# A change to a kernel

A Trainium2 kernel in raw Bass. Each change is traced through the code before it is run; then its result is given, and at the end why.

## The inputs

From the reference program:

~~~python
D_MODEL = 2048
BATCH = 1
SEQ = 256
DEPTH = 1
CHUNK = 64
Q_BLOCK = 128
FOX_HEADS = 8
FOX_HEAD_DIM = 128
DIFF_HEADS = 8
DIFF_QK_DIM = 64
DIFF_HEAD_DIM = 2 * DIFF_QK_DIM
ROPE_DIM = DIFF_QK_DIM // 4
ROPE_THETA = 500000.0
D_FF = 5504
CONV_WIDTH = 3
EPS = 1e-6
NEG_INF = -1e30
FOX_W = FOX_HEADS * FOX_HEAD_DIM
DIFF_W = DIFF_HEADS * DIFF_HEAD_DIM
MIX_W = FOX_W + DIFF_W
IN_COLS = 3 * FOX_W + FOX_HEADS + 3 * DIFF_W
kernel_name = "hybrid_fox_diffattn_convffn"
_drawn_inputs = setup_inputs
def setup_inputs(seed: int = 0) -> dict:
    key = jax.random.key(seed)
    ks = jax.random.split(key, 20)
    f32 = jnp.float32
    nrm = lambda k, shape, s: jax.random.normal(k, shape, f32) * s
    gain = lambda k, shape: 1.0 + 0.02 * jax.random.normal(k, shape, f32)
    return {
        "x": jax.random.normal(ks[0], (BATCH, SEQ, D_MODEL), f32),
        "norm1_g": gain(ks[1], (DEPTH, D_MODEL)),
        "w_in": nrm(ks[2], (DEPTH, D_MODEL, IN_COLS), D_MODEL ** -0.5),
        "b_forget": 3.0 + 0.5 * jax.random.normal(ks[3], (DEPTH, FOX_HEADS), f32),
        "fox_q_g": gain(ks[4], (DEPTH, FOX_HEAD_DIM)),
        "fox_k_g": gain(ks[5], (DEPTH, FOX_HEAD_DIM)),
        "diff_q_g": gain(ks[6], (DEPTH, DIFF_QK_DIM)),
        "diff_k_g": gain(ks[7], (DEPTH, DIFF_QK_DIM)),
        "lam_q1": nrm(ks[8], (DEPTH, DIFF_QK_DIM), 0.1),
        "lam_k1": nrm(ks[9], (DEPTH, DIFF_QK_DIM), 0.1),
        "lam_q2": nrm(ks[10], (DEPTH, DIFF_QK_DIM), 0.1),
        "lam_k2": nrm(ks[11], (DEPTH, DIFF_QK_DIM), 0.1),
        "diff_subln_g": gain(ks[12], (DEPTH, DIFF_HEAD_DIM)),
        "w_out": nrm(ks[13], (DEPTH, MIX_W, D_MODEL), MIX_W ** -0.5),
        "norm2_g": gain(ks[14], (DEPTH, D_MODEL)),
        "w_up": nrm(ks[15], (DEPTH, D_MODEL, 2 * D_FF), D_MODEL ** -0.5),
        "conv_w": nrm(ks[16], (DEPTH, CONV_WIDTH, 2 * D_FF), CONV_WIDTH ** -0.5),
        "conv_b": nrm(ks[17], (DEPTH, 2 * D_FF), 0.02),
        "w_down": nrm(ks[18], (DEPTH, D_FF, D_MODEL), D_FF ** -0.5),
    }
def setup_inputs(seed=0):
    import zlib
    import numpy as np
    out = dict(_drawn_inputs(seed))
    spreads = {}
    factors = {'norm1_g': 2.754,
     'fox_q_g': 8.0,
     'fox_k_g': 8.0,
     'diff_q_g': 4.749,
     'diff_k_g': 5.14,
     'lam_k1': 8.0,
     'lam_q2': 8.0,
     'diff_subln_g': 5.8,
     'norm2_g': 4.179,
     'conv_b': 4.385}
    for name, (base, spread) in spreads.items():
        noise = np.random.default_rng([zlib.crc32(name.encode()), seed]).standard_normal(out[name].shape)
        drawn = base * np.exp(spread * noise) if base else spread * noise
        out[name] = __import__('jax').numpy.asarray(drawn.astype(out[name].dtype))
    for name, factor in factors.items():
        out[name] = (out[name] * factor).astype(out[name].dtype)
    return out
~~~

## The kernel

This version passes the check below. Parts that the changes do not touch are left out, as marked.

~~~python
from contextlib import ExitStack
import numpy as np
import concourse.bass as bass
from concourse import mybir
F32 = mybir.dt.float32
F32R = mybir.dt.float32r
ALU = mybir.AluOpType
ACT = mybir.ActivationFunctionType
AX_X = mybir.AxisListType.X
P = 128
S, D, F = 256, 2048, 5504
H = 8
HD = 128
HEADS = 2 * H
M = S // P
KT = D // P
FT = F // P
QKV = 3 * HD
CHUNK, ROPE_HALF, DQK = 64, 8, 64
EPS = 1e-6
NEG = -1e30
LAMBDA_INIT = 0.2
RING = 4
# ... lines 24 to 30 stand in the diff
FULL = FT // BATCH
LAST = FT - FULL * BATCH
# ... lines 33 to 40 left out
BLOCK = 512
HALF = BLOCK // 2
OUT_BLOCKS = D // BLOCK
TILES = BLOCK // P
BLOCKS = [(m, blk) for blk in range(2) for m in range(M)]
SROW = P + S
TW = 8 * 4 * ROPE_HALF
C_TRIG, C_ID, C_DM, C_FM, C_END = np.cumsum([0, 8 * ROPE_HALF, P, SROW, SROW]).tolist()
# ... lines 49 to 52 left out
B_T, B_S, B_O = 4, 5, 7
UP_BANKS = [[0, 1, 2, 3], [4, 5, 6, 7]]
PAIR = [(h, b) for b in range(3) for h in (0, 1)] + [(0, 3)] + [(h, c - h) for c in range(4, 8) for h in (0, 1)] + [(1, 7)]
# ... lines 56 to 72 stand in the diff
        def sem(name):
            return ctx.enter_context(nc.semaphore(name))
        ps = ctx.enter_context(nc.psum_tensor("ps", [P, 8 * 512], F32))
        raw = sb("raw", RING * PW)
        w_hi = sb("w_hi", RING * PW, F32R)
        w_lo = sb("w_lo", RING * PW, F32R)
# ... lines 79 to 88 left out
        xs = sb("xs", KT * 2 * S, F32R, stack=up_in)
        with ExitStack() as att:
            def sa(name, cols, dt=F32, parts=P):
                return sb(name, cols, dt, parts, att)
            with ExitStack() as early:
                raw_ahead = sb("raw_ahead", AHEAD * W0, stack=early)
            mixed = sa("mixed", KT * 2 * S, F32R)
# ... lines 96 to 117 left out
            r1 = sa("r1", M)
# ... lines 119 to 123 left out
            sg = sa("sg", 1)
            with ExitStack() as early:
                xtok = sb("xtok", M * D, stack=early)
            cbc = sa("cbc", H * S)
            s_sb = sa("s_sb", 2 * SROW)
# ... lines 129 to 135 stand in the diff
        a_s = sb("a_s", RING * 2 * S, F32R, stack=hidden)
        ut, utT = [sb(n, M * 2 * UW, stack=hidden) for n in ("ut", "utT")]
# ... lines 138 to 148 left out
        w_first, hi_first, lo_first = sem("w_first"), sem("hi_first"), sem("lo_first")
        chunk_ready, fox_landed, fox_ready = sem("chunk_ready"), sem("fox_landed"), sem("fox_ready")
        r1_in, r1_ln, r1_guess, r1_sq, r1_half = [sem("r1_" + n) for n in ("in", "ln", "guess", "sq", "half")]
        rstd_in, rstd_ln, rstd_guess, rstd_sq = [sem("rstd_" + n) for n in ("in", "ln", "guess", "sq")]
        ors_in, ors_ln, ors_guess, ors_sq, ors_half = [sem("ors_" + n) for n in ("in", "ln", "guess", "sq", "half")]
        r2_in, r2_ln, r2_guess, r2_sq, r2_half = [sem("r2_" + n) for n in ("in", "ln", "guess", "sq", "half")]
        xhi_ready, xs_ready = sem("xhi_ready"), sem("xs_ready")
        xsum_done, xsum_added = sem("xsum_done"), sem("xsum_added")
        r1_ready, eps_ready = sem("r1_ready"), sem("eps_ready")
        hi_ready, split_done, piece_used = sem("hi_ready"), sem("split_done"), sem("piece_used")
# ... lines 159 to 163 left out
        p_turned, p_stored, p_landed, p_copied = sem("p_turned"), sem("p_stored"), sem("p_landed"), sem("p_copied")
        tp_done, qkT_ready, s_done = sem("tp_done"), sem("qkT_ready"), sem("s_done")
# ... lines 166 to 172 stand in the diff
        z_abs, z_ln = sem("z_abs"), sem("z_ln")
        head_bias, z_raw = sem("head_bias"), sem("z_raw")
# ... lines 175 to 182 left out
        def bank(b, lo=0, n=512):
            return ps[:, b * 512 + lo:b * 512 + lo + n]
        def f32(ap):
            return ap.bitcast(F32)
        def slot(t, s, n=PW, at=0):
            return t[:, s * PW + at:s * PW + at + n]
# ... lines 189 to 198 left out
        def tile(t, i, n=S, width=S, at=0):
            return t[:, bass.ds(i * width + at, n)]
        def weave(ap):
# ... lines 202 to 207 stand in the diff
            return ap.rearrange("p (j k) -> p k j", k=2)
        def down_bank(o, m, blk):
# ... lines 210 to 216 left out
        def x1_block(o, m, blk, at=0, n=BLOCK):
# ... lines 218 to 220 left out
        ident = const[:, C_ID:C_ID + P]
        block = ctx.enter_context(nc.Block())
        @block.sync
        def _(sp):
# ... lines 225 to 244 left out
            def in_pieces(i):
                for b in range(RING):
                    sp.wait_ge(split_done, i * RING + (b - RING + 1))
                    sp.dma_start(slot(raw, b, W1), win_d[bass.ds(i * (RING * P) + (b - 8) * P, P), :]
                                 ).then_inc(raw_landed[b], 16)
            def load_piece(g):
                sp.wait_ge(split_done, g - RING + 1)
                if g < IN_PIECES:
                    sp.dma_start(slot(raw, g % RING, W1), win_d[(g - 8) * P:(g - 7) * P, :]).then_inc(raw_landed[g % RING], 16)
# ... lines 254 to 256 left out
            def store_p(f):
                sp.wait_ge(p_turned, bounced(f))
                if f > P0:
                    sp.wait_ge(p_landed, 64 * bounced(f - 1))
                sp.dma_start(p_d, pdT[:]).then_inc(p_stored, 16)
            def read_p(f):
                sp.wait_ge(p_stored, 16 * bounced(f))
                if P0 < f <= H + 1:
                    sp.wait_ge(p_copied, bounced(f - 1))
                if f > H + 1:
                    sp.wait_ge(pv_done, f - 1)
# ... lines 268 to 273 stand in the diff
                    sp.wait_ge(xs_ready, KT)
                sp.dma_start(xT[:, c * PW:(c + 1) * PW], xtok_d[m][:, k * PW:(k + 1) * PW]).then_inc(x_again, 16)
            sp.dma_start(const[:, 0:C_EARLY], const_d[:, 0:C_EARLY]).then_inc(const_landed, 16)
            with sp.Fori(4, 2 * P0 + 2) as i:
                in_pieces(i)
            for f in range(P0, HEADS):
                for b in range(8):
# ... lines 281 to 289 stand in the diff
                        read_p(f)
# ... lines 291 to 301 left out
            def rest_pieces(first, stop, w):
                with sp.Fori(first // RING, stop // RING) as i:
                    for b in range(RING):
                        sp.wait_ge(split_done, i * RING + (b - RING + 1))
# ... lines 306 to 310 left out
            for g in range(ALL_PIECES // RING * RING, ALL_PIECES):
                sp.wait_ge(split_done, g - RING + 1)
# ... lines 313 to 326 left out
        def _(pe):
            def mm3_tokens(p, W, kt, s, k2):
                wh, wl = weave(slot(w_hi, s, W, k2 * W)), weave(slot(w_lo, s, W, k2 * W))
                for m in range(M):
                    o = bank(2 * p + m, 0, W)
                    xh = xs[:, kt * 2 * S + m * P:kt * 2 * S + (m + 1) * P]
                    xl = xs[:, kt * 2 * S + S + m * P:kt * 2 * S + S + (m + 1) * P]
# ... lines 334 to 346 left out
            def scores(f, kind):
                pe.wait_ge(qkT_ready, f)
                rows = [slice(0, P)] if kind == "fox" else [slice(c * DQK, (c + 1) * DQK) for c in range(2)]
                for qb in range(M):
                    for c, r in enumerate(rows):
                        w = (qb + 1) * P
                        last = pe.matmul(bank(B_S + c, qb * P, w), qkT[r, qb * P:(qb + 1) * P], qkT[r, S:S + w], start=True,
                                         stop=True, skip_group_check=True)
                last.then_inc(s_done, 1)
            def prob_transposes(f, kind):
                pe.wait_ge(p_ready, f)
                src = s_sb if kind == "fox" else pd
# ... lines 359 to 375 stand in the diff
                pe.matmul(bank(B_O, P, P), pT[:, P:S], v[0], start=False, stop=False, skip_group_check=True)
                pe.matmul(bank(B_O, P, P), pT[:, S:SROW], v[1], start=False, stop=True,
# ... lines 378 to 394 stand in the diff
                    last = pe.transpose(ps[0:H, B_T * 512 + m * P:B_T * 512 + (m + 1) * P],
                                        z[:, 5 * M * H + m * H:5 * M * H + (m + 1) * H], ident)
                last.then_inc(c_turned, 1)
            def attention_steps(f, p, kind, b, at):
                if b == at.get("turn"):
                    transposes(f, p, kind)
                if b == at["scores"]:
                    scores(f, kind)
# ... lines 403 to 409 stand in the diff
                    pe.wait_ge(evac_done, f * 4 - 4)
                for k2 in range(2):
                    last = mm3_tokens(par, QKV, 2 * b + k2, b % RING, k2)
                last.then_inc(piece_used, 1)
            def frame(f, par, kind, at=None, trail=False, forget=False, spill=False):
                for b in range(8):
                    projection(f, par, b)
                    if trail and b == TRAIL_AT["values"]:
# ... lines 418 to 425 stand in the diff
            pe.wait_ge(ones_set, 1)
# ... lines 427 to 438 stand in the diff
                last.then_inc(piece_used, 1)
            for b in range(8):
# ... lines 441 to 448 left out
                if b == 6:
                    pe.wait_ge(rowmax_done, 1)
                    scores(2, "diff")
                    prob_transposes(1, "diff")
                if b == 7:
# ... lines 454 to 472 stand in the diff
            frame(H + 2, 0, "fox", BLOCK_AT, spill=True)
            with pe.Fori(H // 2 + 1, H - 1) as i:
                frame(i * 2 + 1, 1, "fox", BLOCK_AT, spill=True)
                frame(i * 2 + 2, 0, "fox", BLOCK_AT, spill=True)
            frame(HEADS - 1, 1, "fox", BLOCK_AT, spill=True)
            def out_piece(blk, b):
                g = 8 * blk + b
                pe.wait_ge(split_done, OUT0 + g + 1)
                if b == 0 and blk < 2:
                    pe.wait_ge(evac_done, 4 * (HEADS - 1 + blk))
                for k2 in range(2):
                    kt = 2 * b + k2
                    if blk == 0 and kt >= KT - 2:
                        pe.wait_ge(mixlo_done, kt + 1)
                    wh, wl = [weave(slot(w, g % RING, BLOCK, k2 * BLOCK)) for w in (w_hi, w_lo)]
                    for m in range(M):
                        xh, xl = [tile(mixed, kt, P, 2 * S, m * S + h * P) for h in range(2)]
                        o = bank(2 * blk + m)
                        pe.matmul(o, xh, wh, start=(kt == 0), stop=False, skip_group_check=True)
                        pe.matmul(o, xh, wl, start=False, stop=False, skip_group_check=True)
                        last = pe.matmul(o, xl, wh, start=False, stop=(kt == KT - 1), skip_group_check=True)
# ... lines 494 to 504 stand in the diff
            def up_piece(nb, k, banks, w):
                pe.wait_ge(split_done, nb * KT + (UP0 + k + 1))
                for m in range(M):
                    xh, xl = [xs[:, k * 2 * S + m * S + h * P:k * 2 * S + m * S + (h + 1) * P] for h in range(2)]
                    for gv in range(2):
                        o = bank(banks[2 * m + gv], 0, w)
                        wh, wl = [weave(slot(t, k % RING, w, gv * w)) for t in (w_hi, w_lo)]
# ... lines 512 to 570 left out
        def _(act):
# ... lines 572 to 606 left out
            def move_qk(f, c):
# ... lines 608 to 610 left out
                src = qnT[32 * i:32 * (i + 1), :].rearrange("p (m n j t) -> p m n j t", m=M, n=2, j=4)[:, :, :, jj]
# ... lines 612 to 615 left out
            def exps(f, kind):
                act.wait_ge(negmax_done, f)
                for c in range(1 if kind == "fox" else 2):
                    for qb in range(2):
                        lo, n = c * SROW + qb * P, P * (1 + qb)
# ... lines 621 to 624 left out
            def copy_pT(f, unscaled=False):
                act.wait_ge(pt_done, pe_turned(f))
                if unscaled:
                    act.wait_ge(r1_ready, 1)
                    act.activation(pT[:, 0:S], bank(B_T, 0, S), ACT.Copy, scale=r1[:, 0:1])
# ... lines 630 to 647 stand in the diff
                    last = act.activation(osq[:, m * P:(m + 1) * P], bank(B_O, m * P, P), ACT.Square,
                                          accum_out=oss[:, m:m + 1])
                last.then_inc(osq_done, 1)
            def out_guess(f):
                guess_rsqrt(org[:], oms[:], ors_in, ors_ln, ors_guess, f)
            def attention_steps(f, kind, b, at):
                if b == at.get("turn"):
                    copy_qkT(f, kind)
                if b == at["scores"]:
                    exps(f, kind)
# ... lines 658 to 671 stand in the diff
                        act.activation(z[:, m * H:(m + 1) * H], z[:, m * H:(m + 1) * H], ACT.Copy,
                                       scale=r1[:, m:m + 1]).then_inc(z_evac, 1)
# ... lines 674 to 684 left out
            def frame(f, par, kind, next_kind, at=None, trail=False, last=False, forget=False, blocks=False, spill=False):
                for b in range(8):
                    if b == 7:
                        evacuate(f * 8 + 8, par, par)
                        if next_kind == "diff" or blocks:
                            head_norm(f + 1, next_kind)
# ... lines 691 to 696 stand in the diff
                        for c in range(*MOVES.get(b, (0, 0))):
                            move_qk(f, c)
                        if b == at["scores"]:
# ... lines 700 to 707 stand in the diff
                        forget_steps(b)
            def first_pair(g):
                h, b = PAIR[g]
                if g < HALVED:
                    half = (W1 if h else W0) // 2
                    for k in range(2):
# ... lines 714 to 719 left out
                        act.activation(slot(w_hi, g, half, k * half), slot(raw, g, half, k * half),
                                       ACT.Copy).then_inc(hi_ready if k else hi_first, 1)
# ... lines 722 to 728 left out
                act.activation(slot(w_hi, g % RING, w), first_raw(g, w), ACT.Copy).then_inc(hi_ready, 1)
# ... lines 730 to 747 left out
            for b in range(8):
                if b == 7:
                    exps(2, "diff")
# ... lines 751 to 761 left out
                    exps(1, "diff")
                    copy_qkT(2, "diff")
                if b == 6:
                    copy_pT(1, unscaled=True)
                if b == 7:
                    head_norm(3, "diff")
            for b in range(8):
# ... lines 769 to 790 stand in the diff
            frame(H + 1, 1, "fox", "fox", DIFF_AT, trail=True)
            frame(H + 2, 0, "fox", "fox", BLOCK_AT, blocks=True, spill=True)
            with act.Fori(H // 2 + 1, H - 1) as i:
                frame(i * 2 + 1, 1, "fox", "fox", BLOCK_AT, blocks=True, spill=True)
# ... lines 795 to 801 left out
            def move_x1(blk, c):
# ... lines 803 to 807 left out
                src = turned_block(blk)[32 * i:32 * (i + 1), :]
                src = src.rearrange("p (m n j t) -> p m n j t", m=M, n=TILES, j=4)[:, :, :, jj]
                dst = x1f[32 * jj:32 * (jj + 1), :].rearrange("p (n m t) -> p m n t", n=TILES, m=M)[:, :, :, 32 * i:32 * (i + 1)]
                act.activation(dst, src, ACT.Copy).then_inc(x1_moved, 1)
            def x1_hi(n):
                act.wait_ge(x1_moved, (n // TILES + 1) * 16)
                act.activation(part(tile(xs, n, 2 * S, 2 * S), 0), by_half(tile(x1f, n % TILES)), ACT.Copy,
                               scale=tile(vec, n, 1, 1, V_G2)).then_inc(x1hi_done, 1)
# ... lines 816 to 824 left out
            def out_split(g):
# ... lines 826 to 836 stand in the diff
                    x1_steps(blk - 1, b)
            def evacuate_up(pb, m, par, w):
                act.wait_ge(piece_used, pb * KT + (UP0 + KT))
                if not (isinstance(pb, int) and pb == 0):
                    act.wait_ge(u_turned, pb * 2)
                for gv in range(2):
                    at = (2 * m + gv) * w
                    act.activation(ut[:, at:at + w], bank(UP_BANKS[par][2 * m + gv], 0, w), ACT.Copy,
                                   scale=r2[:, m:m + 1]).then_inc(u_evac, 1)
            def move_up(pb, c, par, w):
# ... lines 847 to 853 left out
                src = utT[32 * i:32 * (i + 1), 0:2 * n * P].rearrange("p (m n j t) -> p m n j t", m=M, n=n, j=4)[:, :, :, jj]
                dst = uT[32 * jj:32 * (jj + 1), par * 2 * BATCH * UB:(par * 2 * BATCH + n) * UB].rearrange("p (n q) -> p n q", q=UB)
                dst = dst[:, :, 2:UB].rearrange("p n (m t) -> p m n t", m=M)[:, :, :, 32 * i:32 * (i + 1)]
                act.activation(dst, src, ACT.Copy).then_inc(u_moved, 1)
            def conv_tap2(pb, t, gate, par, tiles):
# ... lines 859 to 862 left out
                act.activation(conv_half(y2_t, t % 2, gate), pre_conv(par, t if gate else tiles + t, 2), ACT.Identity,
                               scale=tile(conv, i, 1, 8, off + 2), bias=tile(conv, i, 1, 8, off + 3)
# ... lines 865 to 946 left out
        def _(dve):
# ... lines 948 to 1027 left out
            def normalise(f, kind, first=False):
# ... lines 1029 to 1043 left out
                dve.scalar_tensor_tensor(out=rll[:], in0=lsum[:, 0:2], scalar=lams[:, 1:2], in1=rl[:, 2:4], op0=ALU.mult,
                                         op1=ALU.mult).then_inc(lrecip_done, 1)
                dve.wait_ge(lrecip_done, f)
                for qb in range(2):
                    lo, w = qb * P, P * (1 + qb)
# ... lines 1049 to 1052 left out
            def turn_p(f, kind):
                src = s_sb[:, 0:SROW] if kind == "fox" else pd[:]
                dve.wait_ge(p_ready, f)
                if not (isinstance(f, int) and f == P0):
                    dve.wait_ge(p_stored, f * 16 - 16 * P0)
                dve.transpose(pdT[:].rearrange("p (j s t) -> p j s t", j=4, s=3),
                              src.rearrange("p (s j t) -> p j s t", j=4, s=3)).then_inc(p_turned, 1)
            def out_stats(f):
                dve.wait_ge(osq_done, f)
                dve.scalar_tensor_tensor(out=oms[:], in0=oss[:], scalar=1.0 / HD, in1=tile(le, f % 2, M, M), op0=ALU.mult,
                                         op1=ALU.add).then_inc(ors_in, 1)
            def norm_o(f):
                newton(ors[:], oms[:], org[:], onm[:], ors_guess, f, ors_sq, ors_half, ors_done)
                dve.wait_ge(ors_done, f)
# ... lines 1067 to 1081 stand in the diff
                    dve.wait_ge(cbc_landed, 16)
                    dve.wait_ge(cq_landed, 16)
                for qb in range(2):
                    lo, w = qb * P, P * (1 + qb)
# ... lines 1086 to 1089 left out
                last.then_inc(head_bias, H + 1 if first else 1)
            def z_part(i):
                return z[:, i * M * H:(i + 1) * M * H]
            def before_split(f, kind, b, at, trail=False, p_blocks=False):
                if b == at["scores"]:
                    row_maxima(f, kind)
                if b == at["scores"] + 1:
# ... lines 1097 to 1113 stand in the diff
                                  None, ALU.mult)
                dve.scalar_tensor_tensor(out=qsc[:], in0=vec[:, V_DQ:V_DQ + 1], scalar=float(DQK) ** 0.5,
                                         in1=vec[:, V_DK:V_DK + 1], op0=ALU.mult, op1=ALU.mult).then_inc(gains_ready, 1)
                dve.tensor_scalar(sg[:], vec[:, V_SG:V_SG + 1], 1.0 - LAMBDA_INIT, None, ALU.mult)
# ... lines 1118 to 1122 left out
            def mean_square_x():
# ... lines 1124 to 1126 left out
                dve.tensor_scalar(rms_in[:], rms_in[:], 1.0 / D, EPS, ALU.mult, ALU.add).then_inc(r1_in, 1)
                dve.wait_ge(r1_in, 1)
                dve.tensor_scalar(eps_q[:], rms_in[:], DQK * EPS, None, ALU.mult).then_inc(eps_ready, 1)
            def rms_x():
                newton(r1[:], rms_in[:], r1g[:], nt1[:], r1_guess, 1, r1_sq, r1_half, r1_ready)
            def lam():
                dve.wait_ge(lam_exp, 1)
                dve.tensor_tensor(lams[:, 0:1], lams[:, 3:4], lams[:, 2:3], ALU.subtract).then_inc(par_step, 1)
# ... lines 1135 to 1144 left out
            def forget_log():
                dve.wait_ge(z_ln, 1)
                dve.tensor_tensor(z_part(5), z_part(4), z_part(0), ALU.subtract).then_inc(nlf_ready, 1)
# ... lines 1148 to 1158 left out
            def frame(f, p, kind, next_kind, at=None, trail=False, last=False, forget=False, turn=False, spill=False,
                      p_blocks=True):
                for b in range(8):
                    before_split(f, kind, b, at, trail, p_blocks)
                    if b == 7:
                        norm_stats(f + 1, next_kind)
                        if p_blocks and at is BLOCK_AT:
                            turn_p(f, kind)
                        norm_apply(f + 1, 1 - p, next_kind)
                    if forget and b == FORGET_AT["log"]:
                        forget_log()
# ... lines 1170 to 1175 stand in the diff
                    if forget:
                        forget_steps(b)
            def first_pair(g):
# ... lines 1179 to 1181 left out
                if g < HALVED:
                    half = (W1 if h else W0) // 2
                    for k in range(2):
                        if h == 0:
                            x_lo(2 * b + k)
                        dve.wait_ge(hi_ready if k else hi_first, g + 1)
                        dve.tensor_tensor(slot(w_lo, g, half, k * half), slot(raw, g, half, k * half),
                                          f32(slot(w_hi, g, half, k * half)),
                                          ALU.subtract).then_inc(split_done if k else lo_first, 1)
# ... lines 1191 to 1195 left out
                dve.wait_ge(hi_ready, g + 1)
                dve.tensor_tensor(slot(w_lo, g % RING, w), first_raw(g, w), f32(slot(w_hi, g % RING, w)),
                                  ALU.subtract).then_inc(split_done, 1)
# ... lines 1199 to 1214 left out
            for b in range(8):
                if b == 3:
                    row_maxima(1, "diff")
                if b == 5:
                    normalise(1, "diff", first=True)
                if b == 6:
                    dve.wait_ge(p_ready, 1)
                    row_maxima(2, "diff")
# ... lines 1223 to 1228 stand in the diff
                    norm_apply(2, 1, "diff")
                if b == 2:
                    lam()
                if b == 7:
# ... lines 1233 to 1247 stand in the diff
                if b == 0:
# ... lines 1249 to 1257 stand in the diff
            frame(H + 2, 1, "fox", "fox", BLOCK_AT, turn=True, spill=True)
# ... lines 1259 to 1265 stand in the diff
                    dve.wait_ge(x_again, 64)
                for m in range(M):
                    x1 = x1_block(0, m, blk)
                    dve.tensor_tensor(x1, bank(2 * blk + m), x1, ALU.add).then_inc(x1_done, 1)
# ... lines 1270 to 1275 left out
            def x1_lo(n):
                dve.wait_ge(x1hi_done, n + 1)
                xst = tile(xs, n, 2 * S, 2 * S)
                dve.scalar_tensor_tensor(out=part(xst, 1), in0=by_half(tile(x1f, n % TILES)), scalar=tile(vec, n, 1, 1, V_G2),
                                         in1=part(f32(xst), 0), op0=ALU.mult,
                                         op1=ALU.subtract).then_inc(h2_ready, 1)
# ... lines 1282 to 1287 left out
            def out_split(g):
                split_lo(OUT0 + g, g % RING)
# ... lines 1290 to 1296 stand in the diff
                for b in range(8):
# ... lines 1298 to 1307 left out
            def conv_taps(pb, t, gate, par, tiles):
# ... lines 1309 to 1311 left out
                dve.scalar_tensor_tensor(out=y1, in0=pre_conv(par, n, 1), scalar=tile(conv, i, 1, 8, c + 1),
                                         in1=y1, op0=ALU.mult, op1=ALU.add).then_inc(g_y1 if gate else v_y1, 1)
# ... lines 1314 to 1316 left out
                dve.scalar_tensor_tensor(out=y, in0=pre_conv(par, n, 0), scalar=tile(conv, i, 1, 8, c),
                                         in1=y1, op0=ALU.mult, op1=ALU.add).then_inc(g_y if gate else v_y, 1)
# ... lines 1319 to 1481 left out
    turn = 2 * ROPE_HALF
# ... lines 1483 to 1492 left out
    return dict(xT=f(xT), xtok=f(np.asarray(x)[0].reshape(M, P, D)), w0=f(head(0)), win=f(win), wrest=f(np.concatenate([wo, up, down])), const=f(const),
                row=f(row), vec=f(cw))
# ... lines 1495 to 1504 left out
~~~

## The check

Each version is built for the chip and then run in the instruction-level simulator with its race detector on. The run must end, and the outputs must be finite and agree with the reference within bounds. A version can fail by a data race, a semaphore race, a deadlock, NaN or inf, wrong values, a read of memory that it has not written, or a refusal by the build. The simulator fills memory that was never written with NaN and refuses most reads of bytes that still belong to an earlier tile.

## Change 1, to the kernel above

~~~diff
--- before.py
+++ after.py
@@ -24,7 +24,7 @@
 PW = 1024
 W0 = 2 * (QKV + H)
 W1 = 2 * QKV
-WARM_UP = 11
+WARM_UP = 7
 XW = 2 * S
 IN_PIECES = 8 * HEADS
 BATCH = 4
@@ -56,17 +56,19 @@
 X_BEFORE = (2, 4, 6, 7, 9, 11, 13)
 HALVED, AHEAD = 4, 8
 PAIR_END0 = PAIR.index((0, 7)) + 1
-P0, P_STOP = 4, HEADS - 1
+P0, P_STOP = 2, HEADS
 BLOCK_AT = dict(scores=5)
 MOVES = {1: (0, 5), 2: (5, 16)}
 DIFF_AT = dict(turn=2, scores=3)
-TRAIL_AT = dict(values=2, sums=2, norm=2, turn=4, hi=5, lo=6)
+TRAIL_AT = dict(copy=1, values=4, sums=4, stats=5, guess=6, norm=6, mix=5)
 CONV_TAIL = {11 + 3 * t: (FULL - 1, t, BATCH) for t in range(BATCH)} | {28 + 3 * t: (FULL, t, LAST) for t in range(LAST)}
 FORGET_AT = dict(scale=0, logits=0, exp=1, log=2, turn=3)
 OUT_AT = dict(turn=1, scores=2, probs=4, values=5)
+LAST_BLOCK_VALUES = 4
 def hybrid_layer_kernel(nc, xT_d, xtok_d, w0_d, win_d, wrest_d, const_d, row_d, vec_d, out_d):
     c_d = nc.dram_tensor("c_scratch", (H, S), F32, kind="Internal").ap()
     p_d = nc.dram_tensor("p_scratch", (P, SROW), F32, kind="Internal").ap()
+    o_d = nc.dram_tensor("o_scratch", (P, S), F32, kind="Internal").ap()
     with ExitStack() as ctx:
         def sb(name, cols, dt=F32, parts=P, stack=ctx):
             return stack.enter_context(nc.sbuf_tensor(name, [parts, cols], dt))
@@ -129,7 +131,7 @@
             pd, pdT, p_read = [sa(n, SROW) for n in ("pd", "pdT", "p_read")]
             pT = sa("pT", SROW)
             osq = sa("osq", S)
-            on = sa("on", S)
+            on, onT, o_read = [sa(n, S) for n in ("on", "onT", "o_read")]
             qkT = sa("qkT", 512)
             qnT = sa("qnT", 512)
         a_all = sb("a_all", FT * S, stack=hidden)
@@ -166,7 +168,8 @@
         rowmax_done, negmax_done, exp_done = sem("rowmax_done"), sem("negmax_done"), sem("exp_done")
         recip_done, lrecip_done, map2_done, p_ready = sem("recip_done"), sem("lrecip_done"), sem("map2_done"), sem("p_ready")
         pt_done, pT_ready, pv_done = sem("pt_done"), sem("pT_ready"), sem("pv_done")
-        osq_done, oturn_done, ors_done, onorm_done = sem("osq_done"), sem("oturn_done"), sem("ors_done"), sem("onorm_done")
+        osq_done, ors_done, onorm_done = sem("osq_done"), sem("ors_done"), sem("onorm_done")
+        o_turned, o_stored, o_landed = sem("o_turned"), sem("o_stored"), sem("o_landed")
         mixhi_done, mixlo_done = sem("mixhi_done"), sem("mixlo_done")
         par_step, lam_sums, lam_exp, lam_ready = sem("par_step"), sem("lam_sums"), sem("lam_exp"), sem("lam_ready")
         z_step, z_exp, nlf_ready, c_turned, c_ready = sem("z_step"), sem("z_exp"), sem("nlf_ready"), sem("c_turned"), sem("c_ready")
@@ -202,6 +205,10 @@
             return ap.rearrange("p (k q) -> p q k", k=2)
         def part(t, h):
             return t.rearrange("p (k h j) -> p h k j", k=2, h=2)[:, h]
+        def by_blocks(t, h):
+            return t.rearrange("p (k h i t) -> p h k i t", k=2, h=2, i=4)[:, h]
+        def landed_o():
+            return o_read[:].rearrange("p (i m t) -> p m i t", i=4, m=M)
         def by_half(ap):
             return ap.rearrange("p (k j) -> p k j", k=2)
         def by_parity(ap):
@@ -268,6 +275,18 @@
                 for j in range(4):
                     src = p_d[:, j * 3 * 32:(j + 1) * 3 * 32].rearrange("(i r) c -> r i c", i=4)
                     sp.dma_start(p_read[32 * j:32 * (j + 1), :].rearrange("r (i c) -> r i c", i=4), src).then_inc(p_landed, 16)
+            def store_o(f):
+                sp.wait_ge(o_turned, f)
+                if f > 1:
+                    sp.wait_ge(o_landed, 64 * (f - 1))
+                sp.dma_start(o_d, onT[:]).then_inc(o_stored, 16)
+            def read_o(f):
+                sp.wait_ge(o_stored, 16 * f)
+                if f > 1:
+                    sp.wait_ge(mixlo_done, f - 1)
+                for j in range(4):
+                    src = o_d[:, j * 64:(j + 1) * 64].rearrange("(i r) c -> r i c", i=4)
+                    sp.dma_start(o_read[32 * j:32 * (j + 1), :].rearrange("r (i c) -> r i c", i=4), src).then_inc(o_landed, 16)
             def load_x_again(c):
                 m, k = divmod(c, 2)
                 if c == 0:
@@ -281,9 +300,26 @@
                     load_piece(8 * (f + 1) + b)
                     if H + 2 <= f < H + 6 and b == 1:
                         load_x_again(f - (H + 2))
-                    if f <= H + 1 and b == 3:
+                    if f == 2 and b == 7:
+                        store_p(2)
+                    if f == 3:
+                        if b == 1:
+                            read_p(2)
+                        if b == 3:
+                            store_o(1)
+                        if b == 4:
+                            store_p(3)
+                        if b == 5:
+                            read_o(1)
+                        if b == 6:
+                            read_p(3)
+                    if 4 <= f <= H + 2 and b == 0:
+                        store_o(f - 2)
+                    if 4 <= f <= H + 2 and b == 2:
+                        read_o(f - 2)
+                    if 4 <= f <= H + 1 and b == 3:
                         store_p(f)
-                    if f <= H + 1 and b == 5:
+                    if 4 <= f <= H + 1 and b == 5:
                         read_p(f)
                     if H + 1 < f < P_STOP and b == 6:
                         store_p(f)
@@ -359,17 +395,17 @@
                 for i in range(3):
                     last = pe.transpose(bank(B_T, i * P, P), src[:, i * P:(i + 1) * P], ident)
                 last.then_inc(pt_done, 1)
-            def values(f, p, kind, first=False):
+            def values(f, p, kind, first=False, o=B_O):
                 if isinstance(f, int) and P0 <= f <= H:
                     pe.wait_ge(p_copied, bounced(f))
                 else:
                     pe.wait_ge(pT_ready, pe_turned(f))
-                if not first:
-                    pe.wait_ge(mixlo_done, f - 1)
+                if kind == "diff" and not first:
+                    pe.wait_ge(onorm_done, f - 1)
                 v = [qkv[:, (p * M + m) * QKV + 2 * HD:(p * M + m + 1) * QKV] for m in range(M)]
                 if kind == "fox":
-                    pe.matmul(bank(B_O, 0, S), v[0], pT[:, 0:S], start=True, stop=False, skip_group_check=True)
-                    pe.matmul(bank(B_O, P, P), v[1], pT[:, S:SROW], start=False, stop=True,
+                    pe.matmul(bank(o, 0, S), v[0], pT[:, 0:S], start=True, stop=False, skip_group_check=True)
+                    pe.matmul(bank(o, P, P), v[1], pT[:, S:SROW], start=False, stop=True,
                               skip_group_check=True).then_inc(pv_done, 1)
                     return
                 pe.matmul(bank(B_O, 0, P), pT[:, 0:P], v[0], start=True, stop=True, skip_group_check=True)
@@ -378,17 +414,15 @@
                           skip_group_check=True).then_inc(pv_done, 1)
             def block_values(f, p):
                 pe.wait_ge(p_landed, f * 64 - 64 * (P0 - 1))
-                pe.wait_ge(mixlo_done, f - 1)
+                if isinstance(f, int) and f == H + 1:
+                    pe.wait_ge(onorm_done, H)
+                else:
+                    pe.wait_ge(mixlo_done, f - 1)
                 v = [qkv[:, (p * M + m) * QKV + 2 * HD:(p * M + m + 1) * QKV] for m in range(M)]
                 turned = p_read[:].rearrange("p (i s t) -> p s i t", i=4, s=3)
                 pe.matmul(bank(B_O, 0, S), v[0], turned[:, 0:2], start=True, stop=False, skip_group_check=True)
                 pe.matmul(bank(B_O, P, P), v[1], turned[:, 2], start=False, stop=True,
                           skip_group_check=True).then_inc(pv_done, 1)
-            def out_transposes(f):
-                pe.wait_ge(onorm_done, f)
-                for m in range(M):
-                    last = pe.transpose(bank(B_O, S + m * P, P), on[:, m * P:(m + 1) * P], ident)
-                last.then_inc(oturn_done, 1)
             def forget_turn():
                 pe.wait_ge(nlf_ready, 1)
                 for m in range(M):
@@ -403,7 +437,7 @@
                 if b == at.get("probs"):
                     prob_transposes(f, kind)
                 if b == at.get("values"):
-                    values(f, p, kind)
+                    values(f, p, kind, o=B_T)
             def projection(f, par, b):
                 pe.wait_ge(split_done, f * 8 + (b + 1))
                 if b == 0:
@@ -418,8 +452,6 @@
                         values(f - 1, par, "diff")
                     if spill and b == 5:
                         block_values(f - 1, par)
-                    if trail and b == TRAIL_AT["turn"]:
-                        out_transposes(f - 1)
                     attention_steps(f, 1 - par, kind, b, at)
                     if forget and b == FORGET_AT["turn"]:
                         forget_turn()
@@ -427,12 +459,27 @@
             scratch = bank(B_S + 1)
             for _ in range(WARM_UP):
                 pe.matmul(scratch, warm_r[:, 0:P], weave(warm_r[:]), start=True, stop=True, skip_group_check=True)
+            def high_parts_first(h, b, g, k2):
+                W, kt = QKV if h else QKV + H, 2 * b + k2
+                wh, wl = weave(slot(w_hi, g, W, k2 * W)), weave(slot(w_lo, g, W, k2 * W))
+                xh, xl = [[xs[:, kt * 2 * S + i * S + m * P:kt * 2 * S + i * S + (m + 1) * P] for m in range(M)] for i in range(2)]
+                pe.wait_ge(hi_ready if k2 else hi_first, g + 1)
+                pe.wait_ge(xhi_ready, kt + 1)
+                for m in range(M):
+                    pe.matmul(bank(2 * h + m, 0, W), xh[m], wh, start=(kt == 0), stop=False, skip_group_check=True)
+                pe.wait_ge(xs_ready, kt + 1)
+                for m in range(M):
+                    pe.matmul(bank(2 * h + m, 0, W), xl[m], wh, start=False, stop=False, skip_group_check=True)
+                pe.wait_ge(split_done if k2 else lo_first, g + 1)
+                for m in range(M):
+                    last = pe.matmul(bank(2 * h + m, 0, W), xh[m], wl, start=False, stop=False, skip_group_check=True)
+                return last
             for g, (h, b) in enumerate(PAIR):
                 for k2 in range(2):
-                    if g < HALVED and k2 == 0:
-                        pe.wait_ge(lo_first, g + 1)
-                    else:
-                        pe.wait_ge(split_done, g + 1)
+                    if g < HALVED:
+                        last = high_parts_first(h, b, g, k2)
+                        continue
+                    pe.wait_ge(split_done, g + 1)
                     if h == 0:
                         pe.wait_ge(xs_ready, 2 * b + k2 + 1)
                     last = mm3_tokens(h, QKV if h else QKV + H, 2 * b + k2, g % RING, k2)
@@ -454,19 +501,12 @@
                     values(1, 2, "diff", first=True)
             for b in range(8):
                 projection(3, 1, b)
-                if b == 0:
-                    prob_transposes(2, "diff")
                 if b == 3:
-                    out_transposes(1)
-                    pe.wait_ge(pT_ready, 2)
                     transposes(3, 0, "diff")
                 if b == 4:
+                    scores(3, "diff")
+                if b == 5:
                     values(2, 1, "diff")
-                    scores(3, "diff")
-                if b == 6:
-                    out_transposes(2)
-                if b == 7:
-                    prob_transposes(3, "diff")
             for f in range(4, H + 1):
                 frame(f, f % 2, "diff", DIFF_AT, trail=True, forget=f == 5)
             frame(H + 1, 1, "fox", DIFF_AT, trail=True)
@@ -494,11 +534,9 @@
                 last.then_inc(piece_used, 1)
             for b in range(8):
                 out_piece(0, b)
-                if b == 0:
-                    prob_transposes(HEADS - 1, "fox")
-                if b == 1:
-                    values(HEADS - 1, 0, "fox")
                 attention_steps(HEADS, 1, "fox", b, OUT_AT)
+                if b == LAST_BLOCK_VALUES:
+                    block_values(HEADS - 1, 0)
             for blk in range(1, OUT_BLOCKS):
                 for b in range(8):
                     out_piece(blk, b)
@@ -630,18 +668,23 @@
                     act.activation(pT[:, S:SROW], bank(B_T, S, P), ACT.Copy, scale=r1[:, 1:2]).then_inc(pT_ready, 1)
                     return
                 act.activation(pT[:], bank(B_T, 0, SROW), ACT.Copy).then_inc(pT_ready, 1)
-            def copy_p(f):
+            def copy_p(f, unscaled=False):
                 act.wait_ge(p_landed, 64 * bounced(f))
-                act.activation(pT[:].rearrange("p (s i t) -> p s i t", i=4, s=3),
-                               p_read[:].rearrange("p (i s t) -> p s i t", i=4, s=3), ACT.Copy).then_inc(p_copied, 1)
-            def mix_hi(f, kind):
-                act.wait_ge(pv_done if kind == "fox" else oturn_done, f)
+                to = pT[:].rearrange("p (s i t) -> p s i t", i=4, s=3)
+                landed = p_read[:].rearrange("p (i s t) -> p s i t", i=4, s=3)
+                if unscaled:
+                    act.activation(to[:, 0:2], landed[:, 0:2], ACT.Copy, scale=r1[:, 0:1])
+                    act.activation(to[:, 2], landed[:, 2], ACT.Copy, scale=r1[:, 1:2]).then_inc(p_copied, 1)
+                    return
+                act.activation(to, landed, ACT.Copy).then_inc(p_copied, 1)
+            def mix_hi(f, kind, o=B_O):
+                mxt = tile(mixed, f - 1, 2 * S, 2 * S)
                 if kind == "fox":
-                    src, scale = bank(B_O, 0, S), 1.0
-                else:
-                    src, scale = bank(B_O, S, S), sg[:]
-                act.activation(part(tile(mixed, f - 1, 2 * S, 2 * S), 0), by_half(src), ACT.Copy,
-                               scale=scale).then_inc(mixhi_done, 1)
+                    act.wait_ge(pv_done, f)
+                    act.activation(part(mxt, 0), by_half(bank(o, 0, S)), ACT.Copy).then_inc(mixhi_done, 1)
+                    return
+                act.wait_ge(o_landed, 64 * f)
+                act.activation(by_blocks(mxt, 0), landed_o(), ACT.Copy, scale=sg[:]).then_inc(mixhi_done, 1)
             def out_sums(f):
                 act.wait_ge(pv_done, f)
                 for m in range(M):
@@ -658,14 +701,14 @@
                 if b == at.get("probs"):
                     copy_pT(f)
                 if b == at.get("values") and kind == "fox":
-                    mix_hi(f, kind)
+                    mix_hi(f, kind, B_T)
             def trailing_steps(f, b):
+                if b == TRAIL_AT["copy"]:
+                    copy_p(f - 1)
                 if b == TRAIL_AT["sums"]:
                     out_sums(f - 1)
-                if b == TRAIL_AT["norm"]:
+                if b == TRAIL_AT["guess"]:
                     out_guess(f - 1)
-                if b == TRAIL_AT["hi"]:
-                    mix_hi(f - 1, "diff")
             def forget_steps(b):
                 if b == FORGET_AT["scale"]:
                     for m in range(M):
@@ -691,6 +734,10 @@
                     split_next(f, b, PW if last and b >= 4 else W1)
                     if b == 7 and next_kind == "fox" and not blocks:
                         head_norm(f + 1, next_kind)
+                    if isinstance(f, int) and f == 4 and b == 1:
+                        mix_hi(1, "diff")
+                    if isinstance(f, int) and f <= H + 2 and b == TRAIL_AT["mix"]:
+                        mix_hi(f - 2, "diff")
                     if spill and b == 5:
                         mix_hi(f - 1, "fox")
                     if blocks:
@@ -700,8 +747,6 @@
                             exps(f, kind)
                     else:
                         attention_steps(f, kind, b, at)
-                    if trail and b == 0 and f > P0:
-                        copy_p(f - 1)
                     if trail:
                         trailing_steps(f, b)
                     if forget:
@@ -769,22 +814,20 @@
                 if b == 7:
                     evacuate(32, 1, 1)
                     head_norm(4, "diff")
-                    copy_pT(3)
                 split_next(3, b)
                 if b == 0:
                     out_sums(1)
                 if b == 1:
                     out_guess(1)
-                    copy_pT(2, unscaled=True)
                 if b == 3:
-                    mix_hi(1, "diff")
                     copy_qkT(3, "diff")
+                    copy_p(2, unscaled=True)
                 if b == 4:
-                    out_sums(2)
-                    out_guess(2)
                     exps(3, "diff")
                 if b == 5:
-                    mix_hi(2, "diff")
+                    out_sums(2)
+                if b == 6:
+                    out_guess(2)
             act.wait_ge(z_raw, 1)
             for f in range(4, H + 1):
                 frame(f, f % 2, "diff", "diff" if f < H else "fox", DIFF_AT, trail=True, forget=f == 5)
@@ -826,11 +869,9 @@
                 split_hi(OUT0 + g, g % RING, OUT0 // RING + 1 + g // RING)
             for b in range(8):
                 out_split(b + 4)
-                if b == 0:
-                    copy_pT(HEADS - 1)
-                if b == 1:
+                attention_steps(HEADS, "fox", b, OUT_AT)
+                if b == LAST_BLOCK_VALUES:
                     mix_hi(HEADS - 1, "fox")
-                attention_steps(HEADS, "fox", b, OUT_AT)
             for blk in range(1, OUT_BLOCKS):
                 for b in range(8):
                     out_split(8 * blk + b + 4)
@@ -1067,15 +1108,23 @@
                 for m in range(M):
                     last = dve.tensor_scalar(on[:, m * P:(m + 1) * P], bank(B_O, m * P, P), ors[:, m:m + 1], None, ALU.mult)
                 last.then_inc(onorm_done, 1)
-            def mix_lo(f, kind):
+            def turn_o(f):
+                dve.wait_ge(onorm_done, f)
+                if f > 1:
+                    dve.wait_ge(o_stored, 16 * (f - 1))
+                dve.transpose(onT[:].rearrange("p (j m t) -> p j m t", j=4, m=M),
+                              on[:].rearrange("p (m j t) -> p j m t", j=4, m=M)).then_inc(o_turned, 1)
+            def mix_lo(f, kind, o=B_O):
                 dve.wait_ge(mixhi_done, f)
                 mxt = tile(mixed, f - 1, 2 * S, 2 * S)
                 if kind == "fox":
-                    dve.tensor_tensor(part(mxt, 1), by_half(bank(B_O, 0, S)), part(f32(mxt), 0),
+                    dve.tensor_tensor(part(mxt, 1), by_half(bank(o, 0, S)), part(f32(mxt), 0),
                                       ALU.subtract).then_inc(mixlo_done, 1)
                 else:
-                    dve.scalar_tensor_tensor(out=part(mxt, 1), in0=by_half(bank(B_O, S, S)), scalar=sg[:],
-                                             in1=part(f32(mxt), 0), op0=ALU.mult, op1=ALU.subtract).then_inc(mixlo_done, 1)
+                    for m in range(M):
+                        last = dve.scalar_tensor_tensor(out=by_blocks(mxt, 1)[:, m], in0=landed_o()[:, m], scalar=sg[:],
+                                                        in1=by_blocks(f32(mxt), 0)[:, m], op0=ALU.mult, op1=ALU.subtract)
+                    last.then_inc(mixlo_done, 1)
             def forget_bias(f):
                 first = isinstance(f, int) and f == H + 1
                 if first:
@@ -1097,17 +1146,16 @@
                     normalise(f, kind)
                     if p_blocks and at is not BLOCK_AT:
                         turn_p(f, kind)
-                if trail and b == TRAIL_AT["lo"]:
-                    mix_lo(f - 1, "diff")
             def after_split(f, kind, b, at, trail=False):
                 if kind == "fox" and b == 0:
                     forget_bias(f)
-                if trail and b == TRAIL_AT["sums"]:
+                if trail and b == TRAIL_AT["stats"]:
                     out_stats(f - 1)
                 if trail and b == TRAIL_AT["norm"]:
                     norm_o(f - 1)
+                    turn_o(f - 1)
                 if b == at.get("values") and kind == "fox":
-                    mix_lo(f, kind)
+                    mix_lo(f, kind, B_T)
             def parameters():
                 dve.wait_ge(row_landed, 16)
                 dve.tensor_scalar(row[:, R_BF - 4 * ROPE_HALF:R_BF], row[:, R_BF - 4 * ROPE_HALF:R_BF], float(DQK) ** 0.5,
@@ -1170,6 +1218,10 @@
                     split_next(f, b, PW if last and b >= 4 else W1)
                     if turn and b == 7:
                         turn_qk(f + 1, 1 - p)
+                    if isinstance(f, int) and f == 4 and b == 1:
+                        mix_lo(1, "diff")
+                    if isinstance(f, int) and f <= H + 2 and b == TRAIL_AT["mix"]:
+                        mix_lo(f - 2, "diff")
                     if spill and b == 5:
                         mix_lo(f - 1, "fox")
                     after_split(f, kind, b, at, trail)
@@ -1223,6 +1275,7 @@
                 if b == 7:
                     dve.wait_ge(pt_done, 1)
                     normalise(2, "diff")
+                    turn_p(2, "diff")
                     norm_stats(3, "diff")
                 split_next(2, b)
                 if b == 0:
@@ -1233,15 +1286,11 @@
                     norm_apply(3, 0, "diff")
             for b in range(8):
                 if b == 4:
-                    out_stats(2)
                     dve.wait_ge(p_ready, 2)
                     row_maxima(3, "diff")
-                    norm_o(2)
                 if b == 5:
-                    dve.wait_ge(pt_done, 2)
                     normalise(3, "diff")
-                if b == 6:
-                    mix_lo(2, "diff")
+                    turn_p(3, "diff")
                 if b == 7:
                     norm_stats(4, "diff")
                     norm_apply(4, 1, "diff")
@@ -1249,9 +1298,13 @@
                     out_stats(1)
                 if b == 1:
                     norm_o(1)
+                    turn_o(1)
                 split_next(3, b)
-                if b == 2:
-                    mix_lo(1, "diff")
+                if b == 5:
+                    out_stats(2)
+                if b == 6:
+                    norm_o(2)
+                    turn_o(2)
             for f in range(4, H + 1):
                 frame(f, 1 - f % 2, "diff", "diff" if f < H else "fox", DIFF_AT, trail=True, forget=f == 5)
             frame(H + 1, 0, "fox", "fox", DIFF_AT, trail=True, turn=True)
@@ -1259,7 +1312,7 @@
             with dve.Fori(H // 2 + 1, H - 1) as i:
                 frame(i * 2 + 1, 0, "fox", "fox", BLOCK_AT, turn=True, spill=True)
                 frame(i * 2 + 2, 1, "fox", "fox", BLOCK_AT, turn=True, spill=True)
-            frame(HEADS - 1, 0, "fox", "fox", BLOCK_AT, last=True, spill=True, p_blocks=False)
+            frame(HEADS - 1, 0, "fox", "fox", BLOCK_AT, last=True, spill=True)
             def x1_add(blk):
                 dve.wait_ge(piece_used, OUT0 + 8 * (blk + 1))
                 if blk == 0:
@@ -1290,7 +1343,7 @@
             for b in range(8):
                 before_split(HEADS, "fox", b, OUT_AT)
                 out_split(b + 4)
-                if b == 1:
+                if b == LAST_BLOCK_VALUES:
                     mix_lo(HEADS - 1, "fox")
                 after_split(HEADS, "fox", b, OUT_AT)
             for blk in range(1, OUT_BLOCKS):
~~~

### Trace

1. Hunks in order.
   - Constants: WARM_UP 7, P0 2, P_STOP 16, new TRAIL_AT, LAST_BLOCK_VALUES 4, DRAM `o_d`.
   - Buffers `onT`, `o_read` (256 columns each); semaphores o_turned, o_stored, o_landed replace oturn_done; views `by_blocks`, `landed_o`.
   - SP: `store_o`, `read_o`, new schedule.
   - PE: `values` gets bank `o`, `block_values` another wait, `out_transposes` goes, `high_parts_first` is new, head 3's frame and the output block are re-timed.
   - ACT: `copy_p` unscaled, `mix_hi` from o_read or bank `o`, re-timed.
   - DVE: `turn_o`, `mix_lo` in two parts, turn_p for heads 2, 3 and 15.

2. Layout of the new bounce. `turn_o` transposes 32x32 blocks: onT[32i+a, 64j+32m+t] = on[32i+t, 128m+32j+a]. The reads put o_d[32i+r, 64j+c] at o_read[32j+r, 64i+c]. Hence o_read[32j+r, 64i+32m+t] = on[32i+t, 128m+32j+r], so the partition is the head dimension and (i,t) the token. `by_blocks` splits 512 = 2·2·4·32 and pairs k with m, as `part` and `by_half` do. `sg[:]` is per head dimension. The layout is right, and no dim steps partitions on the SBUF side.

3. Can o_read, onT or o_d be overwritten early? turn_o(f) waits o_stored 16(f-1); store_o(f) waits o_landed 64(f-1); read_o(f) waits mixlo_done f-1. For f=2 these are 16, 64 and 1; for f=8 they are 112, 448 and 7. mix_hi(f) waits 64f, all four DMAs of that head, and the next four start only after mixlo. No wait can be met by other DMAs. `on` is read by turn_o and rewritten by the next norm_o on DVE; that norm_o first waits `ors_done`, whose increment sits on a DVE instruction after the turn_o.

4. Piece loads with P0=2: `Fori(4, 6)` covers pieces 16..23, then f=2 begins at 24. That joins exactly. Frame 2 b=7 loads 31 and store_p(2) waits p_turned 1, given by turn_p(2) in DVE frame 2 b=7.

5. Frame 3, hunting a deadlock. SP b=1: read_p(2) after store 1. ACT b=3: copy_p(2) waits p_landed 64. SP b=3: store_o(1) needs turn_o(1), DVE b=1, with out_guess(1) in ACT b=1. SP b=4: store_p(3) needs turn_p(3), DVE b=5 before its split; that needs exps(3), ACT b=4, and scores(3), PE b=4. Loads already reach piece 36, beyond those splits. SP b=6: read_p(3) waits p_copied 1, given at ACT b=3. PE b=5: values(2) waits p_copied 1 and onorm_done 1. No cycle appears.

6. The removed `pe.wait_ge(pT_ready, 2)` guarded B_T before transposes(3). prob_transposes(2) is gone too; values(1) waited for the first pT, hence for the read of B_T. Bank 4 is free. scores(3) rewrites banks 5 and 6: qkT_ready 3 comes from ACT after exps(2), so that closes. pT before copy_p(2): out_sums(1) waited pv_done 1 on ACT. pT before copy_p(3): out_sums(2) waited pv_done 2.

7. Does head 2 keep its scaling? copy_p unscaled gives segments 0 and 1 r1[:,0] and segment 2 r1[:,1], as copy_pT did for key blocks 0 and 1. r1_ready was already waited for in copy_pT(1).

8. Middle trip, frame 6. store_o(4) b=0 uses turn_o(4) from frame 5 b=6. read_o(4) b=2 needs mixlo 3, frame 5 b=5. copy_p(5) b=1, values(5) b=4 with onorm_done 4, sums b=4, stats and mix(4) b=5, guess and norm b=6. turn_o(5) waits o_stored 64, four stores, the fourth made in this frame. `le` is chosen by f%2: normalise(6) at b=4 takes slot 0 while out_stats(5) reads slot 1. V of head 5 is consumed before evacuation at b=7, since out_sums waited pv_done.

9. mixlo order at the seam: frame 4 gives 1 at b=1 and 2 at b=5; frame 10 gives 8 and then 9 at b=5. Could block_values(9) overwrite B_O under norm_o(8)? It waits onorm_done 8, which follows the ACT squares through osq_done and the norm chain. It need not await mix(8), which reads SBUF. block_values(10) waits mixlo 9.

10. Head 15. The line after `store_p(f)` is `read_p(f)` under the same test, and P_STOP=16 admits f=15. DVE turns it at frame 15 b=7; SP waits p_turned 14, then p_stored, then pv_done 14 from PE frame 15 b=5. Loads are far enough ahead for DVE to reach b=7. In the output block b=4, block_values waits p_landed 15·64-64=896, which is 14 reads. Its V slot is 0, as in the old values(15, 0).

11. s_sb between heads 15 and 16: exps(16) waits negmax_done 16, produced by DVE after turn_p(15). Closed. prob_transposes(16) is the second PE turn. The body of `pe_turned` is left out; its old results had to be 1,2,3,4,5 for heads 1,2,3,15,16, and P_STOP-P0 goes from 11 to 14, which would give 2. The printed lines show no conflict.

12. values(16) goes to B_T. pT_ready follows ACT's read of B_T, so overwriting is ordered. Output block 2 uses banks 4 and 5: PE waited mixlo_done 16 at kt=15 of block 0, after the last read of bank 4. Are mixed tiles ready in block 0? Through kt=12, mixlo 13 was waited by block_values(14); kt=13 is read at b=6, after block_values(15) waited 14; kt 14 and 15 have their own waits. ACT and DVE both mix 15 at b=4 and 16 at b=5, matching pv_done order.

13. high_parts_first: the first four pairs are (0,0),(1,0),(0,1),(1,1). Halves 392 and 384 match k2*W. The wh read waits hi_first or hi_ready g+1, the xl read xs_ready, the wl read lo_first or split_done. Only kt=0 has start, once per bank before its other products. `last` feeds piece_used. The xhi producer is left out; its name is old and xs_ready still follows it.

14. Could onT or o_read hit xtok's reused bytes? DVE writes onT after the r1 chain and head 1's values, long after x is summed. Operands: DVE transpose SBUF to SBUF, ACT and DVE on SBUF, bank 4 fp32 reads; all legal. Growth is 2 KiB per partition in `att`; the total cannot be formed.

15. Weighing: nothing found fails. The riskiest access is block_values(9) writing B_O without mixlo, closed by `pe.wait_ge(onorm_done, H)`; next is values(16) in bank 4, closed by pT_ready and mixlo_done 16. What remains is the unseen space total and helper bodies. The forecast is a pass.

Verdict before the run: it passes the check (chance of passing: 84 in 100).

### Result

The version passed the check. It also gave the right result on a Trainium2 chip.

## Why change 1 passed

A near version failed with a data race:

~~~text
PsumBankConflict: PSUM bank conflict (core 0): PE WRITE(ps) and the earlier Activation READ(ps) both use PSUM bank 7, partitions 0-31, and nothing orders them: the earlier instruction is Activation instruction #486 and engine PE is only synchronized with Activation instructions through #485.
Prior Instruction I-6601 : ACT Activation wait:S[pv_done]>=15 out=[dt.float32r@mixed_set+7168:[[8192, 128], [256, 2], [1, 128]]] in=[dt.float32@ps_set+3584:[[4096, 128], [1, 256]], 0, 1, 0] func=ActivationFunctionType.Copy  update:S[mixhi_done]++1
[cut]
~~~

From that version to this one:

~~~diff
--- before.py
+++ after.py
@@ -396,5 +396,5 @@
                     last = pe.transpose(bank(B_T, i * P, P), src[:, i * P:(i + 1) * P], ident)
                 last.then_inc(pt_done, 1)
-            def values(f, p, kind, first=False, at=0):
+            def values(f, p, kind, first=False, o=B_O):
                 if isinstance(f, int) and P0 <= f <= H:
                     pe.wait_ge(p_copied, bounced(f))
@@ -405,6 +405,6 @@
                 v = [qkv[:, (p * M + m) * QKV + 2 * HD:(p * M + m + 1) * QKV] for m in range(M)]
                 if kind == "fox":
-                    pe.matmul(bank(B_O, at, S), v[0], pT[:, 0:S], start=True, stop=False, skip_group_check=True)
-                    pe.matmul(bank(B_O, at + P, P), v[1], pT[:, S:SROW], start=False, stop=True,
+                    pe.matmul(bank(o, 0, S), v[0], pT[:, 0:S], start=True, stop=False, skip_group_check=True)
+                    pe.matmul(bank(o, P, P), v[1], pT[:, S:SROW], start=False, stop=True,
                               skip_group_check=True).then_inc(pv_done, 1)
                     return
@@ -438,5 +438,5 @@
                     prob_transposes(f, kind)
                 if b == at.get("values"):
-                    values(f, p, kind, at=S)
+                    values(f, p, kind, o=B_T)
             def projection(f, par, b):
                 pe.wait_ge(split_done, f * 8 + (b + 1))
@@ -678,9 +678,9 @@
                     return
                 act.activation(to, landed, ACT.Copy).then_inc(p_copied, 1)
-            def mix_hi(f, kind, at=0):
+            def mix_hi(f, kind, o=B_O):
                 mxt = tile(mixed, f - 1, 2 * S, 2 * S)
                 if kind == "fox":
                     act.wait_ge(pv_done, f)
-                    act.activation(part(mxt, 0), by_half(bank(B_O, at, S)), ACT.Copy).then_inc(mixhi_done, 1)
+                    act.activation(part(mxt, 0), by_half(bank(o, 0, S)), ACT.Copy).then_inc(mixhi_done, 1)
                     return
                 act.wait_ge(o_landed, 64 * f)
@@ -702,5 +702,5 @@
                     copy_pT(f)
                 if b == at.get("values") and kind == "fox":
-                    mix_hi(f, kind, S)
+                    mix_hi(f, kind, B_T)
             def trailing_steps(f, b):
                 if b == TRAIL_AT["copy"]:
@@ -1115,9 +1115,9 @@
                 dve.transpose(onT[:].rearrange("p (j m t) -> p j m t", j=4, m=M),
                               on[:].rearrange("p (m j t) -> p j m t", j=4, m=M)).then_inc(o_turned, 1)
-            def mix_lo(f, kind, at=0):
+            def mix_lo(f, kind, o=B_O):
                 dve.wait_ge(mixhi_done, f)
                 mxt = tile(mixed, f - 1, 2 * S, 2 * S)
                 if kind == "fox":
-                    dve.tensor_tensor(part(mxt, 1), by_half(bank(B_O, at, S)), part(f32(mxt), 0),
+                    dve.tensor_tensor(part(mxt, 1), by_half(bank(o, 0, S)), part(f32(mxt), 0),
                                       ALU.subtract).then_inc(mixlo_done, 1)
                 else:
@@ -1156,5 +1156,5 @@
                     turn_o(f - 1)
                 if b == at.get("values") and kind == "fox":
-                    mix_lo(f, kind, S)
+                    mix_lo(f, kind, B_T)
             def parameters():
                 dve.wait_ge(row_landed, 16)
~~~

The place most easily broken is the output block. `values` no longer waits on `mixlo_done` for a fox head, so `values(16)` takes only the `pT_ready` wait.

At b = 4, ACT runs `copy_pT(16)` and then `mix_hi(15)`, which reads bank 7 after `pv_done` 15. At b = 5, PE issues `values(16)`. The increment PE waits for precedes the `mix_hi(15)` read.

In the near version `values(16)` wrote `bank(B_O, S, ...)`, the other half of bank 7. The message fits: the ACT read starts at ps+3584 = 7·512 and writes mixed+7168 = 14·512, the tile of head 15. PE is ordered only through #485, likely `copy_pT(16)`. The PE instruction is not named; likely it is the first matmul of `values(16)`.

Disjoint columns do not help. The rule, from the message and the Trainium skill's PSUM page, goes by bank and 32-partition quadrant.

`values(f, p, kind, o=B_T)` moves the product to bank 4. Its last reader there is `copy_pT(16)`, which the `pT_ready` wait orders. `mix_hi` and `mix_lo` follow with `B_T`. Bank 7 is rewritten only in output block 3, after PE has waited `mixlo_done` 16 at kt = 15 of block 0. In the kernel before the change, `pe.wait_ge(mixlo_done, f - 1)` in `values` gave that protection.

The trace in hindsight. The forecast was right. Step 12 decided it: bank 4 for `values(16)`, ordered by `pT_ready`, with later reuse behind `mixlo_done` 16. It did not spell out that bank 7 is still being read by `mix_hi(15)`, the hazard the near version hit, and step 15 ranked `block_values(9)` above it. The recount agrees: pieces 16 to 23, p_landed 896 = 14·64, o_stored 64 = 4·16, P_STOP-P0 from 11 to 14. Step 11 rested on the left-out body of `pe_turned`, step 13 on the left-out xhi producer and step 14 on a space total that cannot be formed; the pass settles all three for this version.

To carry over. When a wait for a PSUM reader is dropped because the new write uses other columns, check every other reader of the same bank and quadrant, and check whether the remaining wait's increment comes before or after that read on its queue.
